# A change to a kernel

A Trainium2 kernel in raw Bass. Each change is traced through the code before it is run; then its result is given, and at the end why.

## The inputs

From the reference program:

~~~python
D_MODEL = 2048
BATCH = 1
SEQ = 256
DEPTH = 2
N_A = DEPTH // 2
N_B = DEPTH - N_A
SSM_WIDTH = D_MODEL
SSM_GROUP = 16
SSM_GROUPS = SSM_WIDTH // SSM_GROUP
SSM_STATE = 64
N_HEADS = 16
N_KV = 4
HPG = N_HEADS // N_KV
HEAD_DIM = D_MODEL // N_HEADS
ATT_WIDTH = N_HEADS * HEAD_DIM
N_BRANCH = 3
CMP_LEN = 32
CMP_STRIDE = 16
SEL_LEN = 64
SEL_TOPK = 16
WINDOW = 512
WIN_QBLOCK = 128
SEL_QCHUNK = 32
SEL_BONUS = 1e3
NEG = -1e30
EPS = 1e-6
DEPTH_2 = 1
GDN_HEADS = 8
GDN_HEAD_DIM = 128
GDN_WIDTH = GDN_HEADS * GDN_HEAD_DIM
GDN_CONV = 4
GDN_CHUNK = 64
MOBA_HEADS = 8
MOBA_HEAD_DIM = 128
MOBA_WIDTH = MOBA_HEADS * MOBA_HEAD_DIM
MOBA_BLOCK = 256
MOBA_TOPK = 3
MOBA_Q_CHUNK = 16
REL_BUCKETS = 32
REL_MAX_DIST = 2048
D_FF = ((8 * D_MODEL // 3 + 255) // 256) * 256
PROJ_SPLITS = (GDN_WIDTH,) * 4 + (GDN_HEADS,) * 2 + (MOBA_WIDTH,) * 3 + (D_MODEL,) * 2
D_PROJ = sum(PROJ_SPLITS)
RMS_EPS = 1e-6
NEG_INF = -1e30
_drawn_inputs = setup_inputs
def setup_inputs(seed=0):
    out = dict(first_inputs(seed))
    for name, value in second_inputs(seed + 1).items():
        if name != "x":
            out[name + "_2"] = value
    return out
def setup_inputs(seed=0):
    import zlib
    import numpy as np
    out = dict(_drawn_inputs(seed))
    spreads = {}
    factors = {'norm_g': 8.0,
     'mod_b': 8.0,
     'ssm_lam_re': 8.0,
     'ssm_b_glu': 8.0,
     'kv_norm_g': 8.0,
     'kv_mod_b': 8.0,
     'cmp_pe': 8.0,
     'cmp_b1': 8.0,
     'cmp_b2': 26.499,
     'q_norm_w_2': 6.084,
     'k_norm_w_2': 5.703}
    for name, (base, spread) in spreads.items():
        noise = np.random.default_rng([zlib.crc32(name.encode()), seed]).standard_normal(out[name].shape)
        drawn = base * np.exp(spread * noise) if base else spread * noise
        out[name] = __import__('jax').numpy.asarray(drawn.astype(out[name].dtype))
    for name, factor in factors.items():
        out[name] = (out[name] * factor).astype(out[name].dtype)
    return out
~~~

## The kernel

This version passes the check below. Parts that the changes do not touch are left out, as marked.

~~~python
import math
from contextlib import ExitStack
import numpy as np
import concourse.bass as bass
import concourse.mybir as mybir
F32 = mybir.dt.float32
ALU = mybir.AluOpType
ACT = mybir.ActivationFunctionType
AX_X = mybir.AxisListType.X
ds = bass.ds
P = 128
T = 256
TT = T // P
D = 2048
KD = D // P
QUARTER = KD // 4
RING = 4
# ... lines 18 to 22 left out
HEADS, KV, HPG, DH = 16, 4, 4, 128
# ... lines 24 to 57 left out
DENSE = {n: 0 if n == "mod0" else c // 2 if n in MIXED else c for n, c in ORDER}
PBASE = {n: sum(DENSE[m] for m, _ in ORDER[:k]) for k, (n, _) in enumerate(ORDER)}
PAIRS = {"mod0": 0} | {n: 8 + 4 * k for k, n in enumerate(MIXED)}
ROWS = ("mod0", "z")
LATE = [("zc", 8), ("zs", 16), ("o", 8), ("gdn", 12), ("za", 4), ("qb", 4), ("kb", 4), ("vb", 4),
        ("ga", 8), ("gb", 4), ("gb2", 4), ("bra", 8), ("brb", 8), ("out2", 8)]
LRING = 3
LBASE = {n: sum(c for _, c in LATE[:k]) for k, (n, _) in enumerate(LATE)}
# ... lines 66 to 76 stand in the diff
def build(nc, t):
    ctx = ExitStack()
    with ctx:
        def sb(name, shape):
# ... lines 81 to 85 left out
        hT = sb("hT", [P, KD, T])
# ... lines 87 to 107 left out
        def B(k, lo=0, n=4096):
            return arena[:, 4096 * k + lo:4096 * k + lo + n]
# ... lines 110 to 157 left out
        def stream_mixed(sp, name, src, mod_src):
            with sp.Fori(0, COUNT[name] // 8) as i:
                def rows(p):
                    for x, (n, r) in enumerate(mod_slots(name, i, p)):
                        load(sp, n, r, mod_src(i, 2 * PAIRS[name] + 2 * p + x))
                for p in range(2):
                    if name in MODS_FIRST:
                        rows(p)
                    for k in (2 * p, 2 * p + 1):
                        n, r = place(name, i, k)
# ... lines 168 to 170 left out
        def tiles_of(name, count=SLOT):
            view = t["t_" + name]
            def src(i, k):
                from_ = view[k:k + 1] if isinstance(i, int) and i == 0 else view[ds(4 * i + k, 1)]
                return (lambda slot: slot[:, 0:count]), from_.rearrange("o p n -> (o p) n")
            return src
        def steps(eng, name, body, count=None):
            count = DENSE[name] if count is None else count
            if count // 4 > 1:
                with eng.Fori(0, count // 4) as i:
                    for k in range(4):
                        body(i, k)
            else:
                for k in range(count - count % 4):
                    body(0, k)
            for k in range(count - count % 4, count):
                body(0, k)
        def place(name, i, k):
# ... lines 189 to 193 left out
        def slot_ready(pe, name, i, k):
            n, r = place(name, i, k)
# ... lines 196 to 249 left out
        def mod_pair(dve, name, i, k):
# ... lines 251 to 254 left out
            s0, s1 = (n % RING for n, _ in slots)
# ... lines 256 to 331 left out
        def pool_squares(pool, name):
# ... lines 333 to 339 left out
            def body(i, k):
                pool.wait_ge(sq_ready, 4 * i + first + k + 1)
                for n, room in enumerate(rooms):
# ... lines 343 to 377 left out
        def pe_o_first(pe, act, first, count):
            n = LBASE["o"]
            w = late_raw[n % LRING][:].rearrange("p (j n) -> p j n", n=SLOT_COLS)
# ... lines 381 to 383 left out
            if first == 0:
                late_ready(pe, n)
                pe.wait_ge(att_ready, KV - 1)
            for m in range(first, first + count):
                f, j = order[m]
                if m == 2 * old:
                    pe.wait_ge(att_ready, KV)
                last = nc.tensor.matmul(out[:, T * f:T * f + T], w[:, j, P * f:P * f + P], act[:, j, :],
                                        start=m == 0, stop=m == 2 * KD - 1)
            if first + count == 2 * KD:
                last.then_inc(late_done, 1)
        def pe_late_residual(pe, name, act, t_all, at):
            for s in range(LCOUNT[name]):
                if s in SPLIT[name]:
                    late_split(pe, name, s, quarters(act), t_all, (at, at))
                elif name == "o":
                    pe_o_first(pe, act, O_AHEAD, 2 * KD - O_AHEAD)
                else:
                    late_plain(pe, name, s, act)
# ... lines 403 to 429 left out
        def dve_scaled_rows(dve, name, r):
            x = tiles(GAINED[name])
            for q in range(4):
                at = slice(QUARTER * q, QUARTER * q + QUARTER)
                nc.vector.tensor_tensor(hT[:, at, :], x[:, at, :], rep(r, QUARTER), ALU.mult).then_inc(h_ready, 1)
            dve.drain()
        def act_late_residual(act, name, dst, k):
# ... lines 437 to 446 left out
            for s in range(LCOUNT[name]):
                if s in SPLIT[name]:
                    late_keep(act, name, s)
                else:
                    late_drain(act, name, s, two_tiles(dst, s))
                if s:
                    squares_of(s - 1)
            squares_of(LCOUNT[name] - 1)
            act_root(act, k)
# ... lines 456 to 461 stand in the diff
                    dve_last_sum(dve, name, s)
                if s + 1 < LCOUNT[name]:
                    dve_sums(dve, name, s + 1)
                if s:
                    dve_join(dve, name, s, two_tiles(out, s))
                wait_out(dve, LBASE[name] + s)
# ... lines 468 to 498 left out
        def dve_residual(dve, name, out, gate):
            def body(i, k):
                if name in TURNS and k % 2 == 0:
                    mod_pair(dve, name, i, k // 2)
                n, r = place(name, i, k)
# ... lines 504 to 520 left out
        late_raw = [ring[:, (EARLY + q) % RING, :] for q in range(LRING)]
        late_spare = ring[:, (EARLY + LRING) % RING, :]
        late_in = [sem(f"late_in{q}") for q in range(LRING)]
        late_done = sem("late_done")
        late_out = [sem(f"late_out{q}") for q in range(2)]
        late_sums = sem("late_sums")
        late_last = sem("late_last")
        late_second = sem("late_second")
# ... lines 529 to 531 left out
        halves_ready = sem("halves_ready")
        def wait_early(eng, s):
            eng.wait_ge(slot_free[s], len(range(s, EARLY, RING)) + 1)
        def wait_out(eng, n):
            eng.wait_ge(late_out[n % 2], n // 2 + 1)
        def wait_stage_out(eng, name):
            n = LBASE[name] + LCOUNT[name] - 1
# ... lines 539 to 544 left out
        def late_load(sp, name, k, count=SLOT):
            n = LBASE[name] + k
            if n < LRING:
                wait_early(sp, (EARLY + n) % RING)
            else:
                sp.wait_ge(late_done, n - LRING + 1)
            sp.dma_start(late_raw[n % LRING][:, 0:count], t["t_" + name][k]).then_inc(late_in[n % LRING], 16)
        def late_stream(sp, name, first=0, last=None):
            for k in range(first, LCOUNT[name] if last is None else last):
                late_load(sp, name, k, 512 * late_half(name))
        def late_ready(pe, n):
            pe.wait_ge(late_in[n % LRING], 16 * (n // LRING + 1))
# ... lines 557 to 561 left out
        def late_plain(pe, name, k, act, first=0, count=None, ready=None, rows=False):
            n, kd = LBASE[name] + k, 2 * late_half(name)
            out = late_bank(n)[0]
            if first == 0:
                late_ready(pe, n)
            w = late_raw[n % LRING][:, 0:SLOT_COLS * kd].rearrange("p (j n) -> p j n", n=SLOT_COLS)
            end = 2 * kd if count is None else first + count
            for x in range(first, end):
                f, j = x // kd, x % kd
                if ready and f == 0 and j % QUARTER == 0:
                    pe.wait_ge(ready[0], ready[1] + j // QUARTER + 1)
                if rows:
                    last = nc.tensor.matmul(out[:, T * f:T * f + T], act[:, j, P * f:P * f + P], w[:, j, :],
                                            start=j == 0, stop=j == kd - 1)
                else:
                    last = nc.tensor.matmul(out[:, T * f:T * f + T], w[:, j, P * f:P * f + P], act[:, j, :],
                                            start=j == 0, stop=j == kd - 1)
            if end == 2 * kd:
                last.then_inc(late_done, 1)
        def late_weights(name, k):
            n, half = LBASE[name] + k, late_half(name)
            return late_raw[n % LRING][:, 0:512 * half].rearrange("p (j a f n) -> p a f j n", a=2, f=2, n=P)
        def late_two_sums(name, k):
            m, half = SPLIT_INDEX[name, k], late_half(name)
            return [late_spare[:, 2048 * (m % 2) + 1024 * q:2048 * (m % 2) + 1024 * q + P * half]
                    .rearrange("p (j n) -> p j n", n=P) for q in range(2)]
# ... lines 588 to 596 left out
        def late_split(pe, name, k, x, t_all, halves, first=0, count=None):
            n, m, half = LBASE[name] + k, SPLIT_INDEX[name, k], late_half(name)
            w, (s1, s2) = late_weights(name, k), late_two_sums(name, k)
            t1, t2, t3, t4 = t_all
            one, two = late_bank(n)
            if first == 0:
                late_ready(pe, n)
            end = 7 * half if count is None else first + count
            for step in range(first, end):
                q, j = step // half, step % half
                if step == 0:
                    pe.wait_ge(halves_ready, halves[0])
                if q == 2 and j == 0:
                    pe.wait_ge(late_sums, m + 1)
                if q == 4 and j == 0:
                    pe.wait_ge(halves_ready, halves[1])
                if q == 5 and j == 0:
                    pe.wait_ge(late_last, m + 1)
                out, at, a, b = ((one, 0, w[:, 0, 0], x[0][0]), (one, 1, w[:, 1, 0], x[1][0]), (one, 2, s2, t2),
                                 (two, 0, s1, t1), (two, 1, w[:, 0, 1], t3), (two, 2, w[:, 1, 0], x[1][1]),
                                 (two, 3, w[:, 1, 1], t4))[q]
                last = nc.tensor.matmul(out[:, P * at:P * at + P], a[:, j, :], tile_at(b, j),
                                        start=j == 0 and q in (0, 3), stop=j == half - 1 and q in (2, 6))
                if j == half - 1 and q == 1:
                    last.then_inc(late_second, 1)
                if j == half - 1 and q == 2:
                    last.then_inc(late_first, 1)
                if step == 7 * half - 1:
                    last.then_inc(late_done, 1)
        def late_keep(act, name, k):
            n, m = LBASE[name] + k, SPLIT_INDEX[name, k]
            loop_wait(act, late_first, m + 1)
            nc.scalar.copy(join_keep[n % 2], late_bank(n)[0][:, 0:P]).then_inc(late_kept, 1)
        def late_drain(act, name, k, to, func=ACT.Copy, scale=1.0, rows=False):
            n = LBASE[name] + k
            loop_wait(act, late_done, n + 1)
            nc.scalar.activation(to, late_bank(n)[0][:].rearrange("p (f n) -> p f n", f=2), func,
                                 scale=scale).then_inc(late_out[n % 2], 1)
        def late_act(act, name, k, x, func):
            act.wait_ge(params_in, 16 * N_PARAMS)
            wait_out(act, LBASE[name] + k)
            nc.scalar.activation(x, x, func).then_inc(late_acted, 1)
        def wait_acted(eng, name, k):
            eng.wait_ge(late_acted, ACT_BASE[name] + k - SPLIT[name][0] + 1)
        def dve_sums(dve, name, k, parts=(0, 1)):
            v, m = nc.vector, SPLIT_INDEX[name, k]
            n = LBASE[name] + k
            w, (s1, s2) = late_weights(name, k), late_two_sums(name, k)
            if 0 in parts:
                if m == 0:
                    wait_early(dve, (EARLY + LRING) % RING)
                dve.wait_ge(late_in[n % LRING], 16 * (n // LRING + 1))
                if m > 1:
                    old, at = SPLITS[m - 2]
                    dve.wait_ge(late_done, LBASE[old] + at + 1)
                v.tensor_tensor(s1, w[:, 0, 1], w[:, 1, 1], ALU.add)
                dve.drain()
                v.tensor_tensor(w[:, 0, 1], w[:, 0, 0], w[:, 0, 1], ALU.subtract)
            if 1 in parts:
                v.tensor_tensor(s2, s1, w[:, 0, 0], ALU.subtract)
                dve.drain().then_inc(late_sums, 1)
        def dve_last_sum(dve, name, k):
            m, w = SPLIT_INDEX[name, k], late_weights(name, k)
            dve.wait_ge(late_second, m + 1)
            nc.vector.tensor_tensor(w[:, 1, 0], w[:, 1, 0], late_two_sums(name, k)[1], ALU.subtract)
            dve.drain().then_inc(late_last, 1)
        def dve_join(dve, name, k, to):
            v, n, m = nc.vector, LBASE[name] + k, SPLIT_INDEX[name, k]
            one, two = late_bank(n)
            dst = to.rearrange("p f n -> p (f n)")
            dve.wait_ge(late_kept, m + 1)
            v.tensor_tensor(dst[:, 0:P], one[:, P:2 * P], join_keep[n % 2], ALU.add)
            v.tensor_tensor(join_two, one[:, 2 * P:3 * P], join_keep[n % 2], ALU.add)
            dve.drain()
            dve.wait_ge(late_done, n + 1)
            v.tensor_tensor(join_pair.rearrange("p (a n) -> p a n", a=2), two[:, 0:2 * P].rearrange("p (a n) -> p a n", a=2),
                            rep(join_two, 2), ALU.add)
            dve.drain()
            v.tensor_tensor(dst[:, P:3 * P], two[:, 2 * P:4 * P], join_pair, ALU.add)
            v.tensor_tensor(dst[:, 3 * P:4 * P], two[:, 0:P], join_pair[:, P:2 * P], ALU.add)
            dve.drain().then_inc(late_out[n % 2], 1)
        def next_split(name, k):
            m = SPLIT_INDEX[name, k] + 1
            return SPLITS[m] if m < len(SPLITS) else None
        def dve_half_sums(dve, x, t_all, parts=(0, 1, 2, 3)):
            v = nc.vector
            t1, t2, t3, t4 = t_all
            def over(out, a, b):
                ends = {0}
                for x_ in (out, b):
                    lengths = [piece.shape[1] for piece in pieces(x_)]
                    ends |= {sum(lengths[:q + 1]) for q in range(len(lengths))}
                ends = sorted(ends)
                for lo, hi in zip(ends, ends[1:]):
                    v.tensor_tensor(tiles_at(out, lo, hi), tiles_at(a, lo, hi), tiles_at(b, lo, hi), ALU.subtract)
            if 0 in parts:
                over(t1, x[0][1], x[0][0])
                dve.drain()
            if 2 in parts:
                over(t3, x[1][1], x[0][1])
            if 1 in parts:
                over(t2, x[1][1], t1)
                dve.drain()
            if 3 in parts:
                over(t4, x[1][0], t2)
        def quarters(x):
            v = x.rearrange("p (j a) (h n) -> p a h j n", a=2, h=2)
            return [[v[:, a, h] for h in range(2)] for a in range(2)]
# ... lines 705 to 720 stand in the diff
                             (small[0:64, 0:64], t["log_step"][0:1, :].to_broadcast([64, 64])),
                             (small[64:128, 0:64], t["log_step"][1:2, :].to_broadcast([64, 64]))):
                sp.dma_start(dst, src).then_inc(cols_in, 16)
            for dst, src in ((con[:, 0:NCON], t["con"]), (xT[:], t["xT"])):
# ... lines 725 to 734 left out
        def act_start(act):
# ... lines 736 to 738 left out
            nc.scalar.activation(c_act[:], col("c"), ACT.Silu).then_inc(c_ready, 1)
# ... lines 740 to 778 left out
        def dve_norm0(dve):
            nc.vector.scalar_tensor_tensor(gain[:], SC0, 1.0, col("norm_g", 0, 16), ALU.add, ALU.mult)
            x4 = xT[:].rearrange("p j (c s) -> p j s c", s=2)
            h4 = hT[:].rearrange("p j (s c) -> p j s c", s=2)
            r4 = rstd[:].rearrange("p (o c s) -> p o s c", o=1, s=2).to_broadcast([P, QUARTER, 2, P])
            for q in range(4):
# ... lines 785 to 787 left out
                for j in range(QUARTER * q, QUARTER * q + QUARTER):
                    last = nc.vector.tensor_scalar(hT[:, j, :], hT[:, j, :], gain[:, j:j + 1], SH0[:, j:j + 1],
# ... lines 790 to 793 left out
        hflat = hT[:].rearrange("p j n -> p (j n)")
# ... lines 795 to 799 left out
        Z = [xflat[:, 1024 * k:1024 * k + 1024] for k in range(2)]
        MS, ZC = xflat[:, 2048:3072], xflat[:, 3072:4096]
# ... lines 802 to 963 left out
        def act_ssm(act):
# ... lines 965 to 982 left out
            nc.scalar.activation(B(1), B(1), ACT.Silu).then_inc(z_kept, 1)
        def pe_ssm(pe):
# ... lines 985 to 994 left out
            def outputs(b):
# ... lines 996 to 1000 left out
                zc, zs = planes(ZC), planes(ZS)
# ... lines 1002 to 1035 left out
        def dve_turns(dve, b):
            dve.wait_ge(turns_ready, b + 1)
            nc.vector.tensor_scalar(ROUNDED, PH, ROUND, ROUND, ALU.add, ALU.subtract).then_inc(rounded, 1)
        def dve_ssm(dve):
# ... lines 1040 to 1046 left out
            for b in range(SBLOCKS):
                z, ms, zc = planes(Z[b % 2]), planes(MS), planes(ZC)
# ... lines 1049 to 1080 left out
        def pool_ssm(pool):
            g = nc.gpsimd
            def turns_of(b):
# ... lines 1084 to 1090 left out
                g.tensor_tensor(PH, PH, ROUNDED, ALU.subtract).then_inc(frac_ready, 1)
# ... lines 1092 to 1131 left out
        zn = arena[:, 4096:4 * 4096].rearrange("p (j n) -> p j n", n=T)
# ... lines 1133 to 1148 left out
        gates_summed = sem("gates_summed")
# ... lines 1150 to 1164 left out
        def dve_norm1(dve):
# ... lines 1166 to 1168 left out
            dve_modulated(dve, hT[:], col("norm_g", 16, 16), SC1, SH1)
# ... lines 1170 to 1184 left out
        def pe_cmp(pe):
            pe.wait_ge(cmp_ready, 1)
            for k in range(2):
                s = slot_ready(pe, "cmp", 0, k)
                for l in range(CMP_LEN):
                    x = cmp_in[k][l // 16].rearrange("p (h a l) -> p h a l", h=KV, l=16)
                    x = x[:, :, l // 16:l // 16 + NCMP, l % 16]
                    last = nc.tensor.matmul(bank[s][:, 0:60].rearrange("p (h a) -> p h a", h=KV),
# ... lines 1193 to 1196 left out
            for h in range(KV):
# ... lines 1198 to 1209 left out
        def dve_cmp(dve):
            dve.wait_ge(cmp_out, 1)
            nc.vector.tensor_tensor(vcr.rearrange("p (h d) -> p h d", h=KV),
                                    A(2)[0:NCMP].rearrange("p (h d) -> p h d", h=KV),
                                    rep(cmp_b2r, KV), ALU.add).then_inc(vc_kept, 1)
        def pe_gates(pe):
            for j in range(KD // 2):
                for q in range(4):
                    k, first = j + KD // 2 * (q // 2), 16 * (q % 2)
                    last = nc.tensor.matmul(A(3, T, T)[32 * q:32 * q + 32, :], w_gate[:, k, first:first + 32], hT[:, k, :],
                                            start=j == 0, stop=j == KD // 2 - 1)
            last.then_inc(gates_summed, 1)
# ... lines 1222 to 1229 left out
        def act_gates_raw(act):
            act.wait_ge(gates_summed, 1)
# ... lines 1232 to 1237 left out
        def act_zc(act):
            for s in range(LCOUNT["zc"]):
                if s == 1:
                    act_gates(act)
                late_keep(act, "zc", s)
# ... lines 1243 to 1251 stand in the diff
                    dve_sums(dve, "zc", s + 1)
# ... lines 1253 to 1281 stand in the diff
                loop_wait(act, o_used, ATT * g + 1)
                nc.scalar.copy(qg, q_all[:, ds(4 * g, 4), :])
                for b in range(2):
                    nc.scalar.copy(vg[:, b], v_row[:, b, :, ds(P * g, P)])
                nc.scalar.copy(vcg, vcr[:, ds(P * g, P)]).then_inc(group_staged, 1)
                for u, (b, f) in enumerate(UNITS):
# ... lines 1288 to 1304 stand in the diff
                    b, f = UNITS[u]
                    if b == "cmp":
                        nk, keys = NCMP, kcT[:, ds(NCMP * g, NCMP)]
                    else:
                        nk, keys = P * (f + 1), (KS, KW)[b][:, ds(T * g, P * (f + 1))]
                    for h in range(HPG):
                        last = nc.tensor.matmul(aux[:, nk * h:nk * h + nk], qg[:, h, P * f:P * f + P], keys,
                                                start=True, stop=True)
# ... lines 1313 to 1321 stand in the diff
                pe.wait_ge(group_staged, g + 1)
                scores(0)
                for u, (b, f) in enumerate(UNITS):
                    nk = NCMP if b == "cmp" else P * (f + 1)
                    fill(done, FILL[u][0])
                    done += FILL[u][0]
                    if (g, u) == (KV - 1, ATT - 1):
                        pe_o_first(pe, tiles(B(1)), 0, O_FILL[0])
                    pe.wait_ge(p_ready, ATT * g + u + 1)
                    pe.wait_ge(o_used, ATT * g + u + 1)
# ... lines 1332 to 1340 left out
                    if u + 1 < ATT:
                        scores(u + 1)
                    fill(done, FILL[u][1])
                    done += FILL[u][1]
                    if (g, u) == (KV - 1, ATT - 1):
                        pe_o_first(pe, tiles(B(1)), O_FILL[0], O_FILL[1])
                    pe.wait_ge(pT_kept, ATT * g + u + 1)
# ... lines 1348 to 1353 left out
                    last.then_inc(o_ready, 1)
        def dve_attend(dve):
            v = nc.vector
# ... lines 1357 to 1362 stand in the diff
                    return x[:, 0:n].rearrange("p (h n) -> p h n", h=4)
                def shifted(u):
                    b, f = UNITS[u]
                    mask = cst("cmp_neg", NCMP * f, NCMP) if b == "cmp" else cst("causal", P - P * f, P * (f + 1))
                    s3 = heads(SS, u)
                    dve.wait_ge(s_ready, ATT * g + u + 1)
# ... lines 1369 to 1372 left out
                    v.tensor_tensor(s3, s3, bc(mx, s3.shape[2]), ALU.subtract).then_inc(s_shifted, 1)
                def weights(u):
                    b, f = UNITS[u]
                    br = 0 if b == "cmp" else b + 1
                    p3 = heads(PP, u)
                    dve.wait_ge(e_ready, ATT * g + u + 1)
# ... lines 1379 to 1382 left out
                    v.tensor_tensor(rc, rc, gates[:, f, ds(4 * g + HEADS * br, 4)], ALU.mult)
# ... lines 1384 to 1386 left out
                        dve.drain()
                        last = v.tensor_tensor(p3, p3, rep(cst("cmp_one", NCMP * f, NCMP), 4), ALU.mult)
                    last.then_inc(p_ready, 1)
# ... lines 1390 to 1405 stand in the diff
                    v.tensor_tensor(z, z, zn[:, ds(4 * g + HEADS * br, 4), :], ALU.add)
                dve.drain().then_inc(att_ready, 1)
        raw = [tiles(B(0, 1024 * k, 1024)) for k in range(2)]
# ... lines 1409 to 1475 left out
        def dve_final0(dve):
# ... lines 1477 to 1488 left out
            for s in range(AHEAD):
                n = LBASE["gdn"] + s
                dve.wait_ge(late_done, n + 1)
# ... lines 1492 to 1503 left out
        def pe_gdn_ahead(pe, s):
            n = LBASE["gdn"] + s
            late_ready(pe, n)
            w = late_raw[n % LRING][:].rearrange("p (j n) -> p j n", n=SLOT_COLS)
            out = late_bank(n)[0]
            last = pe_behind("o", w, out) if s else pe_ahead(pe, "o", w, out)
            last.then_inc(late_done, 1)
        def pe_beta(pe):
            flat = w_beta[:].rearrange("p j n -> p (j n)")
            for j in range(KD // 4):
                for q in range(4):
                    k = 4 * j + q
                    first = 16 * k - (16 if q == 3 else 0)
                    last = nc.tensor.matmul(A(3, T, T)[32 * q:32 * q + 32, :], flat[:, first:first + 32], hT[:, k, :],
# ... lines 1518 to 1539 left out
        def act_raw(act, s):
# ... lines 1541 to 1544 left out
            late_drain(act, "gdn", s, raw[s // 2 % 2][:, 2 * (s % 2):2 * (s % 2) + 2, :])
# ... lines 1546 to 1754 left out
        def act_scan(act):
            def body(h):
# ... lines 1757 to 1776 left out
                else:
                    late_drain(act, "ga", 0, two_tiles(ga_all, 0), ACT.Sigmoid)
                if h > 1:
                    late_act(act, "ga", h - 1, two_tiles(ga_all, h - 1), ACT.Sigmoid)
# ... lines 1781 to 1789 left out
        def pe_scan(pe):
            def body(h):
                done = 0
# ... lines 1793 to 1836 left out
        def dve_scan(dve):
# ... lines 1838 to 1842 left out
            for h in range(GH):
# ... lines 1844 to 1854 left out
                if h == 1:
                    dve.wait_ge(late_done, LBASE["ga"] + 1)
                    dve_half_sums(dve, h_quarters, h_halves, (2,))
                    dve.drain().then_inc(halves_ready, 1)
                if h > 1:
                    dve_join(dve, "ga", h - 1, two_tiles(ga_all, h - 1))
                for c in range(NCH - 1):
# ... lines 1862 to 1869 left out
                    if c == 0 and h == 0:
                        dve.wait_ge(T_out, 16)
                        dve_half_sums(dve, h_quarters, h_halves, (0, 1, 3))
                        dve.drain().then_inc(halves_ready, 1)
                    if c:
                        dve_sums(dve, *(("ga", h + 1) if h + 1 < GH else ("gb", 0)), (c - 1,))
            dve_join(dve, "ga", GH - 1, two_tiles(ga_all, GH - 1))
# ... lines 1877 to 1891 left out
            late_act(act, "ga", GH - 1, two_tiles(ga_all, GH - 1), ACT.Sigmoid)
# ... lines 1893 to 1922 left out
                dve_join(dve, "gb", s, two_tiles(gb_all, s))
# ... lines 1924 to 1930 left out
            dve_join(dve, "gb", 2, two_tiles(gb_all, 2))
# ... lines 1932 to 1984 left out
        def act_qkb(act):
            act.wait_ge(conv_ready, 6)
            for name, dst in (("qb", tiles(B(0, 0, 2048))), ("kb", tiles(B(0, 2048, 2048)))):
                for s in range(LCOUNT[name]):
                    late_drain(act, name, s, two_tiles(dst, s))
            for s in range(LCOUNT["vb"]):
                if s == 3:
                    act_bias(act)
                late_drain(act, "vb", s, vb_row[:, :, SLOT_COLS * s:SLOT_COLS * s + SLOT_COLS])
# ... lines 1994 to 2000 left out
            dve_join(dve, "gb", 3, two_tiles(gb_all, 3))
# ... lines 2002 to 2012 left out
                    late_act(act, "gb2", u - 1, two_tiles(gb_all, 3 + u), ACT.Sigmoid)
            late_act(act, "gb2", 3, two_tiles(gb_all, 7), ACT.Sigmoid)
# ... lines 2015 to 2042 left out
        def dve_moba(dve):
            v = nc.vector
            for u, (g, f) in enumerate(MB):
# ... lines 2046 to 2052 left out
                v.tensor_tensor(s3, scores, bc(mx, nk), ALU.subtract).then_inc(s_shifted, 1)
# ... lines 2054 to 2060 left out
                    dve_join(dve, "gb2", u - 1, two_tiles(gb_all, 3 + u))
# ... lines 2062 to 2078 left out
        def dve_mix(dve):
            v = nc.vector
            ga, gb, x, y = tiles(B(5)), gb_all, tiles(B(0)), tiles(B(2))
            dve_join(dve, "gb2", 3, two_tiles(gb_all, 7))
            for name, s in MIXES:
# ... lines 2084 to 2086 left out
                if s == 0:
                    if name == "bra":
                        dve.wait_ge(late_done, LBASE["bra"])
# ... lines 2090 to 2092 left out
                    dve.drain().then_inc(halves_ready, 1)
# ... lines 2094 to 2096 left out
                if s == 0 and name == "bra":
                    wait_acted(dve, "ga", GH - 1)
                if s == 0 and name == "brb":
                    wait_acted(dve, "gb2", 3)
# ... lines 2101 to 2103 left out
                else:
                    dve.wait_ge(late_done, n + 1)
# ... lines 2106 to 2112 left out
        HALF = KD // 2
# ... lines 2114 to 2143 left out
        def sums(n, half=HALF):
            return [x[:, 0:half * P].rearrange("p (j n) -> p j n", n=P) for x in combo[n % 2]]
        def sp_ffn(sp):
# ... lines 2147 to 2149 left out
            for n in range(FRING):
                sp.wait_ge(late_done, LSLOTS - LRING + n + 1)
# ... lines 2152 to 2165 left out
        def pe_products(n, pair, half, x, halves, begins=True, ends=True):
# ... lines 2167 to 2203 left out
        def act_keep(act, pair, firsts, done):
            loop_wait(act, f_first, firsts)
            nc.scalar.copy(f_keep[pair][:, 0:P], bank[2 * pair][:, 0:P]).then_inc(f_kept, 1)
            loop_wait(act, f_done, done)
            nc.scalar.copy(f_keep[pair][:, P:2 * P], bank[2 * pair + 1][:, 0:P]).then_inc(f_kept, 1)
        def act_ffn(act):
            act.wait_ge(f_out, 1)
            nc.scalar.activation(hid_tiles[:, 0:2, :], hid_tiles[:, 0:2, :], ACT.Silu).then_inc(f_act, 1)
            with act.Fori(0, LOOPS_GU) as i:
                for r in range(6):
                    n = PLAIN + r
                    act_keep(act, n % 2, 6 * i + r + 1, 6 * i + n + 1)
                    if r % 2 == 0:
                        loop_wait(act, f_out, 6 * i + n + 1)
                        nc.scalar.activation(f_gate, f_gate, ACT.Silu).then_inc(f_act, 1)
# ... lines 2219 to 2234 left out
        def dve_halves(dve, x, x1, x2, x3, x4):
            v = nc.vector
            v.tensor_tensor(x1, x[0][1], x[0][0], ALU.subtract)
            v.tensor_tensor(x3, x[1][1], x[0][1], ALU.subtract)
            dve.drain()
            v.tensor_tensor(x2, x[1][1], x1, ALU.subtract)
            dve.drain()
            v.tensor_tensor(x4, x[1][0], x2, ALU.subtract)
        def dve_joined(dve, pair, dst, kept):
            v = nc.vector
            c1, c5 = f_keep[pair][:, 0:P], f_keep[pair][:, P:2 * P]
            first, second = bank[2 * pair], bank[2 * pair + 1]
# ... lines 2247 to 2270 left out
        def dve_ffn(dve):
            dve_rstd(dve, 4)
            dve_scaled_rows(dve, "out2", rstd[:])
            dve_halves(dve, h_quarters, h_1, h_2, h_3, h_4)
# ... lines 2275 to 2307 left out
        def _(sp):
# ... lines 2309 to 2321 left out
            for name in ("zc", "zs", "o", "gdn", "za"):
# ... lines 2323 to 2328 left out
            late_stream(sp, "ga", 0, 2)
            sp_solved(sp)
            sp_rel_out(sp)
            late_stream(sp, "ga", 2)
            late_stream(sp, "gb", 0, 3)
            sp_bias(sp)
            late_stream(sp, "gb", 3)
            for name in ("gb2", "bra", "brb", "out2"):
# ... lines 2337 to 2344 left out
        def _(pe):
            pe_mean_square(pe, B(2))
            pe_mod0(pe)
            dense(pe, "u", hT, ready=(h_ready, 0))
# ... lines 2349 to 2353 left out
            dense(pe, "kv", tiles(B(0)), ready=(h_ready, 4))
            dense_rows(pe, "kvrow", tiles(B(0)))
            pe_cmp(pe)
# ... lines 2357 to 2363 stand in the diff
            pe_late_residual(pe, "o", tiles(B(1)), o_halves, O_H)
            for s in range(LCOUNT["gdn"]):
                if s < AHEAD:
                    pe_gdn_ahead(pe, s)
                else:
                    late_plain(pe, "gdn", s, hT)
# ... lines 2370 to 2394 left out
            for name in ("za", "qb", "kb", "vb"):
                for s in range(LCOUNT[name]):
                    if name == "vb" and s == 3:
                        pe_bias(pe)
                    late_plain(pe, name, s, hT, rows=name == "vb")
            pe.wait_ge(rel_kept, 1)
            pe_scan(pe)
            for s in range(LCOUNT["gb"]):
                first = 0
                if s == 3:
                    late_split(pe, "gb", s, h_quarters, h_halves, (H_H, H_H3), 0, 28)
                    pe_norm_wide(pe, 0)
                    first = 28
                late_split(pe, "gb", s, h_quarters, h_halves, (H_H, H_H3), first, 56 - first)
# ... lines 2409 to 2417 left out
            pe_late_residual(pe, "out2", tiles(B(0)), o_halves, OUT2_H)
            pe_ffn(pe)
        @block.scalar
        def _(act):
# ... lines 2422 to 2438 left out
            for s in range(LCOUNT["gdn"]):
# ... lines 2440 to 2465 left out
            for s in range(LCOUNT["za"]):
                late_drain(act, "za", s, two_tiles(za, s), ACT.Silu)
# ... lines 2468 to 2470 left out
            for s in range(1, LCOUNT["gb"]):
                late_keep(act, "gb", s)
                late_act(act, "gb", s - 1, two_tiles(gb_all, s - 1), ACT.Sigmoid)
            late_act(act, "gb", 3, two_tiles(gb_all, 3), ACT.Sigmoid)
# ... lines 2475 to 2477 left out
            act_ffn(act)
        @block.gpsimd
        def _(pool):
# ... lines 2481 to 2486 stand in the diff
        def _(dve):
            dve_start(dve)
            dve_ssm_params(dve)
# ... lines 2490 to 2562 left out
def ring_tiles(x, w_qg, w_in, kv):
    def cut(w):
        return w.reshape(-1, P, w.shape[1] // SLOT_COLS, SLOT_COLS).transpose(2, 1, 0, 3).reshape(w.shape[1] // SLOT_COLS, P, -1)
    def part(w, first, name):
        return cut(w[:, first:first + SLOT_COLS * (COUNT | LCOUNT)[name]])
    z_first = D + 48
    zs = cut(w_qg[:, z_first + D:z_first + 3 * D])
    return {
# ... lines 2571 to 2575 left out
        "q": cut(w_qg[:, 0:D]), "zc": part(w_qg, z_first, "zc"),
        "zs": zs.reshape(2, 4, 2, P, SLOT).swapaxes(0, 1).reshape(16, P, SLOT),
        "o": cut(x["nsa_w_o"][0]), "gdn": part(w_in, 0, "gdn"), "za": part(w_in, 3072, "za"),
        "qb": part(w_in, 4112, "qb"), "kb": part(w_in, 4112 + D // 2, "kb"), "vb": part(w_in, 6160, "vb"),
        "ga": part(w_in, 7184, "ga"), "gb": part(w_in, 9232, "gb"), "gb2": part(w_in, 9232 + D // 2, "gb2"),
# ... lines 2581 to 2640 left out
~~~

## The check

Each version is built for the chip and then run in the instruction-level simulator with its race detector on. The run must end, and the outputs must be finite and agree with the reference within bounds. A version can fail by a data race, a semaphore race, a deadlock, NaN or inf, wrong values, a read of memory that it has not written, or a refusal by the build. The simulator fills memory that was never written with NaN and refuses most reads of bytes that still belong to an earlier tile.

## Change 1, to the kernel above

~~~diff
--- before.py
+++ after.py
@@ -66,11 +66,11 @@
 LCOUNT = dict(LATE)
 LSLOTS = sum(c for _, c in LATE)
 EARLY = sum(n for _, n in ORDER)
-SPLIT = {"zc": range(8), "o": range(1, 8), "ga": range(1, 8), "gb": range(4), "gb2": range(4),
+SPLIT = {"zc": range(8), "zs": range(16), "o": range(1, 8), "ga": range(1, 8), "gb": range(4), "gb2": range(4),
          "bra": range(1, 8), "brb": (1, 2, 3, 5, 6), "out2": range(1, 8)}
 SPLITS = [(n, k) for n, _ in LATE if n in SPLIT for k in SPLIT[n]]
 SPLIT_INDEX = {x: m for m, x in enumerate(SPLITS)}
-ACTED = ("zc", "ga", "gb", "gb2")
+ACTED = ("zc", "zs", "ga", "gb", "gb2")
 ACT_BASE = {n: sum(len(SPLIT[m]) for m in ACTED[:k]) for k, n in enumerate(ACTED)}
 MODS_FIRST = ("out", "kv", "q")
 TURNS = {n: 4 * k for k, n in enumerate(m for m in MIXED if m not in ROWS)}
@@ -456,6 +456,7 @@
         def dve_late_residual(dve, name, x, t_all, out, gate, g):
             for s in range(LCOUNT[name]):
                 if s == 0:
+                    dve.wait_ge(late_sums, SPLIT_INDEX[name, 1])
                     dve_half_sums(dve, quarters(x), t_all)
                     dve.drain().then_inc(halves_ready, 1)
                 else:
@@ -705,16 +706,16 @@
         def four(x, n):
             return [x[:, n * P * q:n * P * q + n * P].rearrange("p (j n) -> p j n", n=P) for q in range(4)]
         h_quarters = quarters(hT[:])
-        zc_halves = four(B(5), 8)
         o_halves = four(hT[:].rearrange("p j n -> p (j n)"), 8)
         _flat = w_gate[:].rearrange("p j n -> p (j n)")
         h_halves = [con[:, P:9 * P].rearrange("p (j n) -> p j n", n=P),
                     [_flat.rearrange("p (j n) -> p j n", n=P), cmp_w2[:].rearrange("p a (j n) -> p (a j) n", n=P)],
                     h_quarters[0][1],
                     E[:, 1024:2048].rearrange("p (j n) -> p j n", n=P)]
+        zc_halves = [B(4, 1024 * q, 1024).rearrange("p (j n) -> p j n", n=P) for q in range(2)] + [h_quarters[0][1], h_halves[1]]
         bra_halves = four(hT[:].rearrange("p j n -> p (j n)")[:, 0:2048], 4)
         brb_halves = four(hT[:].rearrange("p j n -> p (j n)")[:, 2048:4096], 4)
-        ZC_H, O_H, H_H, H_H3, BRA_H, BRB_H, OUT2_H = range(1, 8)
+        ZC_H, ZC_H3, O_H, H_H, H_H3, BRA_H, BRB_H, OUT2_H = range(1, 9)
         N_PARAMS = 5
         def sp_start(sp):
             for dst, src in ((cols[:], t["cols"]),
@@ -1243,9 +1244,12 @@
                 late_act(act, "zc", s, two_tiles(zn, s), ACT.Silu)
         def dve_zc(dve):
             nc.vector.tensor_tensor(gate_fold, ident[:, 0:64], ident[:, 64:128], ALU.add).then_inc(folds_ready, 1)
-            dve_half_sums(dve, h_quarters, zc_halves)
+            dve_half_sums(dve, h_quarters, zc_halves, (0, 1))
             dve.drain().then_inc(halves_ready, 1)
             dve_sums(dve, "zc", 0)
+            dve.wait_ge(gates_summed, 1)
+            dve_half_sums(dve, h_quarters, zc_halves, (2, 3))
+            dve.drain().then_inc(halves_ready, 1)
             for s in range(LCOUNT["zc"]):
                 dve_last_sum(dve, "zc", s)
                 if s + 1 < LCOUNT["zc"]:
@@ -1253,29 +1257,33 @@
                 dve_join(dve, "zc", s, two_tiles(zn, s))
         UNITS = [("cmp", 0), ("cmp", 1), (0, 0), (0, 1), (1, 0), (1, 1)]
         ATT = len(UNITS)
-        FILL0 = 10
-        FILLS = [[(12, 4), (12, 4), (18, 4), (22, 4), (14, 4), (18, 2)]] * (KV - 1)
-        FILLS += [[(10, 4), (10, 4), (12, 4), (18, 4), (16, 4), (0, 0)]]
+        ZS_STEPS, ZS_SECOND, ZS_FIRST = 56, 16, 24
+        FILL0 = 18
+        FILLS = [[(21, 7), (21, 7), (32, 7), (38, 7), (25, 7), (32, 2)]] * (KV - 1)
+        FILLS += [[(18, 7), (18, 7), (21, 7), (32, 7), (28, 5), (0, 0)]]
         O_FILL = (20, 4)
         O_AHEAD = sum(O_FILL)
-        ENDS = []
-        for _fill in FILLS:
-            _done, _ends = FILL0, {}
-            for _u, _pieces in enumerate(_fill):
-                for _place, _count in enumerate(_pieces):
-                    for _slot in range(_done // (2 * KD), (_done + _count) // (2 * KD)):
-                        _ends[_slot] = (_u, _place)
-                    _done += _count
-            ENDS.append(_ends)
+        def reached(g, k, steps_):
+            done = FILL0
+            for u, pair in enumerate(FILLS[g]):
+                for place_, count in enumerate(pair):
+                    done += count
+                    if ZS_STEPS * k + steps_ <= done:
+                        return 2 * u + place_
+        def zs_slots(g):
+            return [(k, 4 * g + k + 1) for k in range(4) if 4 * g + k + 1 < LCOUNT["zs"]]
+        def zs_rows(s):
+            at = 4 * (s // 4) + HEADS * (1 + s % 4 // 2) + 2 * (s % 2)
+            return zn[:, at:at + 2, :]
         def act_attend(act):
-            def gate_slot(s):
-                at = 4 * (s // 4) + HEADS * (1 + s % 4 // 2) + 2 * (s % 2)
-                late_drain(act, "zs", s, zn[:, at:at + 2, :], ACT.Silu)
-            def gate_drain(g, u, place):
-                for k in range(4):
-                    if 4 * g + k + 1 < LCOUNT["zs"] and ENDS[g][k] == (u, place):
-                        gate_slot(4 * g + k + 1)
-            gate_slot(0)
+            def gate_slots(g, at):
+                for k, s in zs_slots(g):
+                    if reached(g, k, ZS_STEPS) + 1 == at:
+                        late_act(act, "zs", s, zs_rows(s), ACT.Silu)
+                    if reached(g, k, ZS_FIRST) == at:
+                        late_keep(act, "zs", s)
+            late_keep(act, "zs", 0)
+            late_act(act, "zs", 0, zs_rows(0), ACT.Silu)
             act.drain()
             act.wait_ge(vc_kept, 1)
             for g in range(KV):
@@ -1288,17 +1296,39 @@
                     nk = NCMP if b == "cmp" else P * (f + 1)
                     act.wait_ge(s_shifted, ATT * g + u + 1)
                     nc.scalar.activation(PP[:, 0:4 * nk], SS[:, 0:4 * nk], ACT.Exp).then_inc(e_ready, 1)
-                    gate_drain(g, u, 0)
+                    gate_slots(g, 2 * u)
                     act.wait_ge(pT_ready, ATT * g + u + 1)
                     if b == "cmp":
                         last = nc.scalar.copy(PT[0:NCMP, 0:512], A(2)[0:NCMP])
                     else:
                         last = nc.scalar.copy(PT[:, 0:512 * (f + 1)], aux[:, 1024:1024 + 512 * (f + 1)])
                     last.then_inc(pT_kept, 1)
-                    gate_drain(g, u, 1)
+                    gate_slots(g, 2 * u + 1)
+                gate_slots(g, 2 * ATT)
+        def pool_attend(pool):
+            gp = nc.gpsimd
+            pool.wait_ge(late_sums, LCOUNT["zc"])
+            def sums(s):
+                n, m = LBASE["zs"] + s, SPLIT_INDEX["zs", s]
+                w, (s1, s2) = late_weights("zs", s), late_two_sums("zs", s)
+                pool.wait_ge(late_in[n % LRING], 16 * (n // LRING + 1))
+                pool.wait_ge(late_done, n - 1)
+                gp.tensor_tensor(s1, w[:, 0, 1], w[:, 1, 1], ALU.add)
+                pool.drain()
+                gp.tensor_tensor(w[:, 0, 1], w[:, 0, 0], w[:, 0, 1], ALU.subtract)
+                gp.tensor_tensor(s2, s1, w[:, 0, 0], ALU.subtract)
+                pool.drain().then_inc(late_sums, 1)
+            sums(0)
+            for s in range(LCOUNT["zs"]):
+                m, w = SPLIT_INDEX["zs", s], late_weights("zs", s)
+                if s + 1 < LCOUNT["zs"]:
+                    sums(s + 1)
+                pool.wait_ge(late_second, m + 1)
+                gp.tensor_tensor(w[:, 1, 0], w[:, 1, 0], late_two_sums("zs", s)[1], ALU.subtract)
+                pool.drain().then_inc(late_last, 1)
         def pe_attend(pe):
             pe.wait_ge(kc_kept, 1)
-            late_plain(pe, "zs", 0, hT)
+            late_split(pe, "zs", 0, h_quarters, zc_halves, (ZC_H, ZC_H3))
             for g in range(KV):
                 FILL = FILLS[g]
                 def scores(u):
@@ -1313,9 +1343,9 @@
                     last.then_inc(s_ready, 1)
                 def fill(done, count):
                     while count:
-                        k, first = done // (2 * KD), done % (2 * KD)
-                        n = min(count, 2 * KD - first)
-                        late_plain(pe, "zs", 4 * g + k + 1, hT, first, n)
+                        k, first = done // ZS_STEPS, done % ZS_STEPS
+                        n = min(count, ZS_STEPS - first)
+                        late_split(pe, "zs", 4 * g + k + 1, h_quarters, zc_halves, (ZC_H, ZC_H3), first, n)
                         done, count = done + n, count - n
                 fill(0, FILL0)
                 done = FILL0
@@ -1357,6 +1387,11 @@
             dve.wait_ge(gates_kept, 1)
             wait_acted(dve, "zc", LCOUNT["zc"] - 1)
             v.nop().then_inc(o_used, 1)
+            dve_join(dve, "zs", 0, zs_rows(0))
+            def joins(g, at):
+                for k, s in zs_slots(g):
+                    if reached(g, k, ZS_STEPS) == at:
+                        dve_join(dve, "zs", s, zs_rows(s))
             for g in range(KV):
                 def heads(x, u):
                     n = 4 * (NCMP if UNITS[u][0] == "cmp" else P * (UNITS[u][1] + 1))
@@ -1390,16 +1425,16 @@
                 shifted(0)
                 for u, (b, f) in enumerate(UNITS):
                     weights(u)
+                    joins(g, 2 * u)
                     if u + 1 < ATT:
                         shifted(u + 1)
                     br = 0 if b == "cmp" else b + 1
                     if br and f == 0:
-                        n = LBASE["zs"] + 4 * g + 2 * br - 1
-                        wait_out(dve, n - 1)
-                        wait_out(dve, n)
+                        wait_acted(dve, "zs", 4 * g + 2 * br - 1)
                     dve.wait_ge(o_ready, ATT * g + u + 1)
                     z = zn[:, ds(4 * g + HEADS * br, 4), P * f:P * f + P]
                     v.tensor_tensor(z, z, A(2).rearrange("p (h n) -> p h n", h=4), ALU.mult).then_inc(o_used, 1)
+                    joins(g, 2 * u + 1)
                 for br in (1, 2):
                     dve.drain()
                     z = zn[:, ds(4 * g, 4), :]
@@ -2357,7 +2392,7 @@
             dense(pe, "q", hT, ready=(h_ready, 8))
             pe_gates(pe)
             for s in range(LCOUNT["zc"]):
-                late_split(pe, "zc", s, h_quarters, zc_halves, (ZC_H, ZC_H))
+                late_split(pe, "zc", s, h_quarters, zc_halves, (ZC_H, ZC_H3))
                 if s == 0:
                     pe_gates_fold(pe)
             pe_attend(pe)
@@ -2481,6 +2516,7 @@
             pool_ssm(pool)
             pool_glu(pool)
             pool_squares(pool, "out")
+            pool_attend(pool)
             pool_squares(pool, "o")
             pool_squares(pool, "out2")
         @block.vector
~~~

### Trace

1. Hunks in order.
 - `SPLIT`/`ACTED`: zs gains 16 split slots, so `SPLIT_INDEX` and `ACT_BASE` shift by 16 past zs.
 - `dve_late_residual`: a new wait on `late_sums`.
 - `zc_halves`: t1 and t2 move to B(4), t3 to `h_quarters[0][1]` (inside hT), t4 to w_gate/cmp_w2. The `halves_ready` numbers are renumbered.
 - `dve_zc`: half sums in two parts around `gates_summed`.
 - Attend constants: 56-step slots, new `FILLS`, and `reached`, `zs_slots`, `zs_rows`.
 - `act_attend`: keep and activate instead of drain.
 - New `pool_attend`: `late_sums`, `late_last`, late_spare, late_raw.
 - `pe_attend`: `late_split` for zs.
 - `dve_attend`: joins, and `wait_acted` in place of `wait_out`.
 - PE zc call and Pool call list.

2. Half sums. `t3 = x[1][1] - x[0][1]` overwrites x[0][1] in place. Does anything still read x[0][1]? `late_split` reads x[0][0], x[1][0], x[1][1] and t1 to t4 only. Dense q and `pe_gates` read it earlier on PE, and matmuls complete in order, so `dve.wait_ge(gates_summed, 1)` covers them. The same wait covers the w_gate and cmp_w2 reads. t1 and t2 are drained before parts (2, 3). The owners of B(4) at this time are in lines left out.

3. `halves_ready`. zc increments it to 1 and then 2, and o makes it 3. `range(1, 9)` gives ZC_H=1, ZC_H3=2, O_H=3. The counts agree.

4. Pool sums. `SPLIT_INDEX["zs", s]` = 8+s and n = 8+s. late_spare half m%2 was last used by split m-2.
 - s=0: `pool.wait_ge(late_done, n - 1)` waits for 7, and zc 6 raises late_done to 7.
 - s=1: it waits for 8, which is zc 7. PE finished zc 7 only after `late_last` 8, so the DVE read of s2 is over.
 - s=15: it waits for 22, which is zs 13.
 Operands are SBUF only, which is legal for GpSimd. Each core reads its own partitions, and `pool.drain()` stands between s1 and its reader.

5. Shared semaphores. Can increments by DVE and Pool mix?
 - `late_sums`: Pool waits for 8 first, and DVE waits for `SPLIT_INDEX["o", 1]` = 24 before o.
 - `late_last`: Pool's first increment needs `late_second` 9. PE issues that after zc 7, whose q == 5 waited for `late_last` 8.
 - `late_out`: ACT's drain of o slot 0 needs late_done 25, which PE reaches only after `att_ready` KV, so after all DVE joins.
 These close.

6. PSUM. `late_split` also writes `two`. Does that meet A(2)? `PT` is copied from A(2) for cmp and from `aux[:, 1024:...]` otherwise, which suggests A(k) is aux at 512k, apart from the late banks. The definition of late_bank is left out, so this is not settled. Nothing printed shows an overlap.

7. Step totals. Groups 0 to 2: 18 + 28+28+39+45+32+34 = 224 = 4·56. Group 3: 18 + 25+25+28+39+33+0 = 168 = 3·56. Every slot is completed by PE.

8. `reached` for groups 0 to 2. The running sums at places 0 to 11 are 39, 46, 67, 74, 106, 113, 151, 158, 183, 190, 222, 224.
 - 56 is reached at place 2, 112 at 5, 168 at 8, 224 at 11.
 - Firsts: 24 at place 0, 80 at 4, 136 at 6, 192 at 10.
 - ACT's `late_act` therefore falls at 3, 6, 9 and 12. The call `gate_slots(g, 2 * ATT)` catches 12.
 join_keep reuse: `late_keep` of slot k follows `late_act` of k-2 in ACT program order (k=2: place 6, against k=0 at 3). This closes.

9. Waits of DVE in groups 0 to 2. At u=2 (br=1, f=0), `wait_acted(dve, "zs", 4 * g + 1)` concerns k=0: joined at place 2 (u=1) and activated at 3. This is satisfied. At u=4 (br=2, f=0) it concerns slot 4g+3, k=2: `joins(g, 8)` runs right after `weights(4)`, before the wait. ACT activates at place 9, after pT_ready of u=4, which needs p_ready of u=4, already given. This is satisfied.

10. Group 3 has a different FILLS row: `[(18, 7), (18, 7), (21, 7), (32, 7), (28, 5), (0, 0)]`. Its running sums are 36, 43, 61, 68, 89, 96, 128, 135, 163, 168, 168, 168. `zs_slots(3)` gives (0,13), (1,14), (2,15).
 - k=0 reaches 56 at place 2.
 - k=1 reaches 112 at place 6.
 - k=2 needs 168. Place 8 has only 163, so `reached` returns 9.

11. Does DVE at g=3, u=4 still get its activation before its join? Its order there is:
 - `weights(4)`
 - `joins(g, 8)`, where nothing matches
 - `shifted(5)`
 - `wait_acted(dve, "zs", 4 * g + 2 * br - 1)`, which is slot 15
 - the o_ready wait and the multiply
 - `joins(g, 2 * u + 1)` = `joins(3, 9)`, which holds `dve_join` of slot 15

 `wait_acted` needs `late_acted` >= ACT_BASE 8 + 15 + 1 = 24. The 24th increment is `late_act(act, "zs", 15, ...)`, issued by ACT at place 10. It first does `wait_out(act, LBASE[name] + k)` with n=23, that is `late_out[1]` >= 12. The twelfth increment of late_out[1] is the end of `dve_join` for slot 15, since odd n = 1 to 23 are twelve slots. That join lies behind the DVE wait.

12. Can anything else raise these counts? `late_acted` rises only in `late_act`, and the next such call on ACT is for ga, after attend. `late_out[1]` next rises with o slot 1 (n=25), which needs DVE's later join. Neither can run. DVE waits for ACT, ACT waits for DVE, and PE and Pool cannot break the cycle. It involves no timing, so it holds on every schedule. The earlier code had ACT drain slot 15 from PSUM with no DVE join, so its wait did not close a cycle.

13. Remaining place: for PE starting slot k, the join of k-2 lies at least 56 steps back, and two neighbouring places hold at most 45, so its place has passed. There is no further cycle there.

14. Weighing. The owners of B(4) and the definition of late_bank are unseen, so an overlap is possible but shown by no printed line. The cycle of step 11 is certain: in the last group slot 15 ends in place 9, while DVE wants its activation before place 9's join. The forecast is a hang in group 3, unit 4.

Verdict before the run: it deadlocks (chance of passing: 3 in 100).

### Result

The version deadlocked.

~~~text
DeadlockException: Deadlock detected!
simulate(): machine quiescent with 9 timeline(s) still parked — deadlock:
  Core 0: ACT waits for DVE, DVE waits for ACT.
  The program has branches, so an instruction said to be still to come may never run.
  Core 0: ACT is stuck at I-12178 (Activation, kernel.py:639): late_out1 (Sem133) is 11 and must be >= 12. DVE I-15477 (Drain, just before kernel.py:1414) would add 1, but comes 9 instructions after I-15466, where DVE is stuck; 38 more instructions would add to it.
  Core 0: DVE is stuck at I-15466 (EventSemaphore, just before kernel.py:1436): late_acted (Sem139) is 23 and must be >= 24. ACT I-12178 (Activation, kernel.py:639) would add 1, but ACT is stuck at it; 15 more instructions would add to it.
  Core 0: PL is stuck at I-13289 (Memset, kernel.py:338): sq_ready (Sem120) is 9 and must be >= 10. ACT I-12191 (Activation, kernel.py:444) would add 1, but comes 9 instructions after I-12178, where ACT is stuck; 15 more instructions would add to it.
  Core 0: PE is stuck at I-6445 (EventSemaphore, just before kernel.py:1369): p_ready (Sem180) is 23 and must be >= 24. DVE I-15485 (TensorTensor, kernel.py:1420) would add 1, but comes 16 instructions after I-15466, where DVE is stuck; 4 more instructions would add to it.
  Core 0: SP is stuck at I-640 (DMACopy, kernel.py:552): late_
~~~

## Trying a fix

Step 11 found this cycle: ACT's late_out1 at 11, needing 12, is slot 15's missing join; DVE's late_acted at 23, needing 24, is its missing activation. Group 3 must reach 168 steps by place 8, as groups 0 to 2 do. The message is cut at SP.

~~~diff
--- before.py
+++ after.py
@@ -1261,5 +1261,5 @@
         FILL0 = 18
         FILLS = [[(21, 7), (21, 7), (32, 7), (38, 7), (25, 7), (32, 2)]] * (KV - 1)
-        FILLS += [[(18, 7), (18, 7), (21, 7), (32, 7), (28, 5), (0, 0)]]
+        FILLS += [[(18, 7), (18, 7), (21, 7), (32, 7), (33, 0), (0, 0)]]
         O_FILL = (20, 4)
         O_AHEAD = sum(O_FILL)
~~~

Place 8 now ends at 135 + 33 = 168, so joins(3, 8) holds slot 15 before wait_acted, and ACT activates at place 9. Its late_keep stays at place 8, where PE fills before its p_ready wait, so no new cycle arises. The total stays 168 and fill accepts 0. The remaining risk is a race or overlap after attention, in the o stage, which the deadlock kept from running. Chance of passing: 86 in 100.

The patched version passed the check.

The run confirms that with slot 15 complete at place 8 the check passes, the o stage included; the patched version was not run on a chip. It cures the fault and adds no wait. "Group 3 must reach 168 steps by place 8" is too strong: place 9 would do if `joins(g, 2 * u + 1)` stood before `wait_acted`. Given up are five `zs` steps at place 9, so PE has no fill there before `pT_kept` of u=4.

## Why change 1 failed

The rule that decides the case comes from the code and the message: an in-order stream cannot wait for what depends on its own later instruction. Before the change ACT drained slot 15 from PSUM itself, so no DVE join stood behind the DVE wait. The Trainium skill's page on debugging hangs lists an unsatisfiable set of semaphore waits as a cause of kernel hangs, so a chip would hang too (not run).

The trace in hindsight. Steps 10 and 11 decided it, and both hold: the sum of 163 at place 8 against the 168 needed, then the wait in front of the place 9 join. Step 9's contrast with groups 0 to 2, where 183 is reached at place 8, is right, and the run did get through those groups. Step 6, on the banks of `late_bank`, and the owners of B(4) in step 2 rested on left-out lines. The patched version leaves both as they were, which answers them for the simulator only.

To carry over. When work moves from one engine to a join on the engine that later waits for its result, recompute for every row of the schedule table, the last included, whether the join is issued before that wait.
